# A change to a kernel

A Trainium2 kernel in Tile. Each change is traced through the code before it is run; then its result is given, and at the end why.

## The inputs

From the reference program:

~~~python
D_MODEL = 1024
BATCH = 1
SEQ = 512
DEPTH = 1
MEM_LEN = 256
N_HEADS_MLA = 8
QK_NOPE_DIM = 64
QK_ROPE_DIM = 32
QK_HEAD_DIM = QK_NOPE_DIM + QK_ROPE_DIM
V_HEAD_DIM = 64
Q_LORA_RANK = 3 * D_MODEL // 8
KV_LORA_RANK = D_MODEL // 4
MLA_WIDTH = N_HEADS_MLA * V_HEAD_DIM
CONV_WIDTH = D_MODEL // 2
CONV_K = 3
N_HEADS_MEM = 4
MEM_HEAD_DIM = 128
MEM_WIDTH = N_HEADS_MEM * MEM_HEAD_DIM
N_BRANCH = 3
ROPE_BASE = 10000.0
Q_BLOCK = 128
EPS = 1e-6
IN_SIZES = (Q_LORA_RANK, KV_LORA_RANK, QK_ROPE_DIM,
            CONV_WIDTH, CONV_WIDTH, CONV_WIDTH,
            MEM_WIDTH,
            MLA_WIDTH, CONV_WIDTH, MEM_WIDTH,
            N_BRANCH * D_MODEL)
IN_WIDTH = sum(IN_SIZES)
DEPTH_2 = 2
N_MIXERS = 2
SB_HEADS = 16
SB_HEAD_DIM = D_MODEL // SB_HEADS
HG_EXPAND = 128
HG_HEADS = D_MODEL // HG_EXPAND
HG_KEY_DIM = HG_EXPAND
HG_VAL_DIM = D_MODEL // HG_HEADS
HG_CHUNK = 64
D_FF = 4 * D_MODEL
N_SB = (DEPTH_2 + N_MIXERS - 1) // N_MIXERS
def setup_inputs(seed=0):
    out = dict(first_inputs(seed))
    for name, value in second_inputs(seed + 1).items():
        if name != "x":
            out[name + "_2"] = value
    return out
def setup_inputs(seed=0):
    import zlib
    import numpy as np
    out = dict(_drawn_inputs(seed))
    spreads = {}
    factors = {'b_gate': 4.455,
     'q_norm_g': 8.0,
     'kv_norm_g': 8.0,
     'q_head_g': 8.0,
     'k_head_g': 8.0,
     'mem_norm_g': 8.0,
     'mem_q_g': 8.0,
     'mem_k_g': 8.0,
     'norm_gains_2': 3.165,
     'sb_q_gain_2': 8.0,
     'sb_k_gain_2': 8.0,
     'hg_norm_gain_2': 8.0}
    for name, (base, spread) in spreads.items():
        noise = np.random.default_rng([zlib.crc32(name.encode()), seed]).standard_normal(out[name].shape)
        drawn = base * np.exp(spread * noise) if base else spread * noise
        out[name] = __import__('jax').numpy.asarray(drawn.astype(out[name].dtype))
    for name, factor in factors.items():
        out[name] = (out[name] * factor).astype(out[name].dtype)
    return out
~~~

## The kernel

This version passes the check below. Parts that the changes do not touch are left out, as marked.

~~~python
import numpy as np
import concourse.bass as bass
import concourse.tile as tile
from concourse import mybir
F32 = mybir.dt.float32
F32R = mybir.dt.float32r
I32 = mybir.dt.int32
AF = mybir.ActivationFunctionType
ALU = mybir.AluOpType
AX = mybir.AxisListType
PSUM = bass.MemoryType.PSUM
S = 512
D = 1024
SBSTEP = 6500
HGSTEP = 15600
HGLEAD = 4000
SBLEAD = 7000
B1STEP = 9600
B1LEAD = 4000
NT = 4
EPS = 1e-6
MAGIC = float(0x5F3759DF)
O_Q, O_KV, O_PE, O_CB, O_CC, O_CU, O_QM, O_GA, O_GC, O_GM, O_R = np.cumsum(
    [0, 384, 256, 32, 512, 512, 512, 512, 512, 512, 512]
).tolist()
FILL1 = ("qm0 N0 qm1 N1 cc0 qm2 N2 cu0 qm3 N3 cb0 A0 B0 cc1 cu1 B1 A1 cb1 B2 cc2 B3 A2 cu2 B4 cb2 B5 A3 cc3 "
         "B6 cu3 B7 cb3 ga0").split()
def plan():
    p = []
    for i in range(2):
        p.append((("kv", i), 1024))
    p.append((("pe",), 512))
    for i in range(3):
        p.append((("ql", i), 1024))
    for h in range(4):
        p.append((("mk", h), 1024))
    for c in range(4):
        p.append((("mv", c), 1024))
    p.append((("v",), 1024))
    p.append((("kn",), 1024))
    for tok in FILL1:
        if tok[0] == "A":
            p.append((("uq", int(tok[1])), 768))
        elif tok[0] not in "NB":
            p.append(((tok[:2], int(tok[2])), 1024))
    for b in ("ga", "gc", "gm"):
        for i in range(4):
            if (b, i) != ("ga", 0):
                p.append(((b, i), 1024))
    for f in range(8):
        for b in range(3):
            p.append((("r", b, f), 1024))
        p.append((("ba", f), 1024))
        p.append((("bm", f), 512))
    for f in range(8):
        p.append((("wo", f), 1024))
    p += [(("sv", 0, c), 1024) for c in range(4)]
    p += [(("sk", 0), 1024), (("sq", 0), 1024)]
    p += [(("sv", 1, c), 1024) for c in range(4)]
    for pr in range(1, 8):
        p.append((("sk", pr), 1024))
        p.append((("sq", pr), 1024))
    for f in range(8):
        p.append((("so", f), 1024))
    p += plan_mlp(0)
    p += [(("hi", 0, c), 1024) for c in range(4)]
    p += [(("hf", 0), 1024), (("hq", 0), 1024)]
    p += [(("hi", 1, c), 1024) for c in range(4)]
    for h in range(1, 8):
        p += [(("hf", h), 1024), (("hq", h), 1024), (("hg", h - 1), 1024)]
    p.append((("hg", 7), 1024))
    for f in range(8):
        p.append((("ho", f), 1024))
    p += plan_mlp(1)
    return p
def plan_mlp(l):
    p = []
    def w1(q):
        for j in range(8):
            p.append((("w1", l, q, j), 1024))
    def w2(q):
        for f in range(8):
            p.append((("w2", l, q, f), 1024))
# ... lines 84 to 92 left out
def chunk_data(name, I):
    kind = name[0]
    def colblock(w, cols):
        b = w[:, cols]
        nk = b.shape[0] // 128
        return b.reshape(nk, 128, -1).transpose(1, 0, 2).reshape(128, -1)
    def sl(o):
        return slice(o, o + 128)
# ... lines 101 to 105 left out
    if kind == "pe":
        r = np.arange(32)
        return colblock(win, O_PE + np.concatenate([r, (r + 16) % 32]))
    for k, o in (("cb", O_CB), ("cc", O_CC), ("cu", O_CU), ("qm", O_QM), ("ga", O_GA), ("gc", O_GC), ("gm", O_GM)):
        if kind == k:
            return colblock(win, sl(o + 128 * name[1]))
# ... lines 112 to 162 left out
PV = {}
def _pv(name, n):
    PV[name] = (sum(c for _, c in PV.values()), n)
# ... lines 166 to 169 left out
NPV = sum(c for _, c in PV.values())
CST = {"id": (0, 128), "mask": (128, 128), "sel2": (256, 2), "invf": (258, 1), "turn": (259, 1), "sgn": (260, 1),
       "hpi": (261, 1)}
NCST = 262
def layout(I):
    I = {k: np.asarray(v) for k, v in I.items()}
    A = {}
# ... lines 177 to 180 left out
    def cols(v):
        return v.reshape(-1, 128).T
# ... lines 183 to 207 left out
    c[64:, 258] = np.tile(inv, 4)
# ... lines 209 to 220 left out
class Build:
    def __init__(self, tc, A, out, stages=("b1", "sb", "m0", "hg", "m1"), dbg=None):
        self.tc, self.nc, self.A, self.out = tc, tc.nc, A, out
        self.stages = stages
        self.dbg = dbg or {}
        self.pe = 0.0
        self.fill = None
        self.done = set()
        self.uid = 0
    def t(self, pool, shape, dt, tag, **kw):
        self.uid += 1
        return pool.tile(list(shape), dt, tag=tag, name=f"{tag}_{self.uid}", **kw)
    def gap(self, ns):
        if self.fill is None:
            return
        end = self.pe + ns
        while self.pe < end and self.fill is not None:
            if self.step() == "wait":
                break
    def pace(self, target):
        while self.fp < target and self.fill is not None:
            if self.step() == "wait":
                break
    def begin(self, fill):
        self.fill, self.fp = fill, 0.0
    def step(self):
        pe = self.pe
        try:
            return next(self.fill)
        except StopIteration:
            self.fill = None
        finally:
            self.fp += self.pe - pe
    def until(self, tag):
        while tag not in self.done:
            yield "wait"
    def need(self, tag):
        while tag not in self.done:
            assert self.fill is not None, tag
            assert self.step() != "wait", tag
    def drain(self):
        while self.fill is not None:
            assert self.step() != "wait"
    def mm(self, out, lhsT, rhs, start=True, stop=True):
        n = rhs.free_size()
        if lhsT.dtype == F32R:
            self.pe += max(213, n / 2.4) if n < 512 else 216
        else:
            self.pe += max(214, n * 4 / 2.4)
        self.nc.tensor.matmul(out, lhsT=lhsT, rhs=rhs, start=start, stop=stop)
    def mm3(self, out, wh, wl, xh, xl, first, last):
        self.mm(out, wh, xh, first, False)
        self.mm(out, wh, xl, False, False)
        self.mm(out, wl, xh, False, last)
    def w_init(self, pool):
        self.plan = plan()
        self.woff = np.concatenate([[0], np.cumsum([128 * c for _, c in self.plan])]).tolist()
        self.wpool = pool
        self.wraw, self.wsp, self.wq = {}, {}, []
        self.wpos = self.wend = 0
    def w_dma(self, i):
        if i >= len(self.plan) or i in self.wraw or i >= self.wlimit:
            return
        c = self.plan[i][1]
        r = self.t(self.wpool, [128, 1024], F32, "wraw")
        o = self.woff[i]
        self.nc.sync.dma_start(r[:, 0:c], self.A["wall"][o:o + 128 * c].rearrange("(p c) -> p c", p=128))
        self.wraw[i] = r
# ... lines 289 to 296 left out
        def piece(a):
            z = slice(a, min(a + 512, c))
            self.nc.scalar.copy(hi[:, z], r[:, z])
            self.nc.vector.tensor_tensor(lo[:, z], r[:, z], hi[:, z].bitcast(F32), op=ALU.subtract)
# ... lines 301 to 303 left out
    def w_piece(self, upto=None):
        while self.wq and (upto is None or self.wq[0][0] <= upto):
            self.wq.pop(0)[1]()
            if upto is None:
                break
    def w_seek(self, name):
        self.wpos = [n for n, _ in self.plan].index(name)
    def w_get(self, name, ahead=2):
        i = self.wpos
        assert self.plan[i][0] == name, (self.plan[i][0], name)
        self.wpos += 1
        self.w_dma(i)
        self.w_split(i)
        self.w_piece(i)
        for j in range(1, 4):
            self.w_dma(i + j)
        for j in range(1, ahead + 1):
            self.w_split(i + j)
        self.wraw.pop(i, None)
        return self.wsp.pop(i)
    def proj(self, ps, name, xh, xl, off=0, w=None, rows=128):
        if w is None:
            w = self.w_get(name)
        wh, wl = w
        nk = len(xh)
        for k in range(nk):
            o = off + k * rows
            self.mm3(ps, wh[:, o:o + rows], wl[:, o:o + rows], xh[k], xl[k], k == 0, k == nk - 1)
            if k % 2 == 0:
                self.w_piece()
            yield
    def run(self, g):
        for _ in g:
            pass
    def rsqrt(self, v, n):
        g = self.nc.gpsimd
        P = self.cp
# ... lines 341 to 352 left out
    def ssq_mm(self, ps, col, sq, rows=128, rhs=None, ntok=4, step=1, r0=0):
        if rhs is None:
            rhs = self.ones[r0:r0 + rows]
        n = rhs.shape[1]
        for t in range(ntok):
            o = ps[:, col + t:col + t + 1] if n == 1 else ps[:, col + t:col + t + 4 * n - 3:4]
            self.mm(o, sq[r0:r0 + rows, t * 128:(t + 1) * 128], rhs)
    def bcast(self, f, n=4):
        ps = self.t(self.pp, [128, S], F32, "r")
        for t in range(n):
            self.mm(ps[:, t * 128:(t + 1) * 128], f[:, t:t + 1].to_broadcast([128, 128]), self.idn)
        return ps
    def norm_factor(self, acc, n, ntok=4, tag="a"):
        ps = self.t(self.pp, [128, 16], F32, "r")
        self.ssq_mm(ps, 0, acc, ntok=ntok)
        return self.factor_from(ps[:, 0:ntok], n, ntok, tag)
    def factor_from(self, ps, n, w, tag):
        v = self.t(self.cp, [128, 32], F32, "rq_v")[:, 0:w]
        self.nc.vector.tensor_scalar(v, ps, 1.0 / n, EPS, op0=ALU.mult, op1=ALU.add)
        y = self.rsqrt(v, w)
        a = self.t(self.cp, [128, w], F32, tag)
        self.nc.gpsimd.tensor_copy(a, y)
        return a
    def factor_with(self, ps, c, n, w, tag):
        v = self.t(self.cp, [128, 32], F32, "rq_v")[:, 0:w]
        c2 = self.t(self.cp, [128, 32], F32, "rq_c")[:, 0:w]
        self.nc.gpsimd.tensor_tensor(c2, c, c, op=ALU.mult)
        self.nc.vector.tensor_tensor(v, ps, c2, op=ALU.mult)
        self.nc.gpsimd.tensor_scalar(v, v, 1.0 / n, EPS, op0=ALU.mult, op1=ALU.add)
        y = self.rsqrt(v, w)
        a = self.t(self.cp, [128, w], F32, tag)
        self.nc.gpsimd.tensor_tensor(a, y, c, op=ALU.mult)
        return a
    def split(self, pool, src, th, tl, scale=None):
        n = src.free_size()
        p = src.shape[0]
        hi = self.t(pool, [128, S], F32R, th)
        lo = self.t(pool, [128, S], F32R, tl)
        self.split_into(hi[0:p, 0:n], lo[0:p, 0:n], src, scale)
        return hi, lo
    def split_into(self, hi, lo, src, scale=None):
        nc = self.nc
        if scale is None:
            nc.scalar.copy(hi, src)
            nc.vector.tensor_tensor(lo, src, hi.bitcast(F32), op=ALU.subtract)
        else:
            nc.scalar.activation(hi, src, AF.Identity, scale=scale)
            nc.vector.scalar_tensor_tensor(lo, src, scale, hi.bitcast(F32), op0=ALU.mult, op1=ALU.subtract)
    def pvc(self, name, i=0):
        o = PV[name][0] + i
        return self.pv[:, o:o + 1]
    def prep_h(self, k, x, g):
        nc = self.nc
        self.HH[k], self.HL[k] = self.split(self.hp, x, "hh", "hl", scale=g)
        if k == 0:
            self.acc = self.t(self.hp, [128, S], F32, "acc")
            nc.scalar.activation(self.acc, x, AF.Square)
        else:
            sq = self.t(self.q, [128, S], F32, "sq")
            nc.scalar.activation(sq, x, AF.Square)
            nc.vector.tensor_tensor(self.acc, self.acc, sq, op=ALU.add)
    def build(self):
        tc, nc = self.tc, self.nc
        with tc.tile_pool(name="const", bufs=1) as cpool, tc.tile_pool(name="w", bufs=3) as wpool, \
                tc.tile_pool(name="h", bufs=1) as hp, tc.tile_pool(name="cmp", bufs=2) as cp, \
                tc.tile_pool(name="ps", bufs=1, space=PSUM) as pp, tc.manual_schedule(engines={mybir.EngineType.PE, mybir.EngineType.SP}):
# ... lines 419 to 423 left out
            class PP:
                def tile(_, shape, dt, tag, name):
                    return pp.tile(shape, dt, tag=tag, name=name, bufs=bufs[tag])
            self.pp = PP()
            hb = {"hh": 8, "hl": 8, "acc": 1}
            class HP:
                def tile(_, shape, dt, tag, name):
                    return hp.tile(shape, dt, tag=tag, name=name, bufs=hb[tag])
# ... lines 432 to 435 left out
            self.w_seek(first[self.stages[0]])
            nxt = order.index(self.stages[-1]) + 1
            self.wlimit = len(self.plan)
            if nxt < 5:
                self.wlimit = [n for n, _ in self.plan].index(first[order[nxt]])
            if self.stages[0] == "b1":
                self.block1()
            else:
                self.xpool = tc.alloc_tile_pool(name="x", bufs=1)
                self.X = []
                tp = tc.alloc_tile_pool(name="tp", bufs=2, side="right")
                class TP:
                    def tile(_, shape, dt, tag, name):
                        return tp.tile(shape, dt, tag=tag, name=name, bufs=2)
# ... lines 450 to 465 left out
            self.xpool.release()
    def end_x(self, f, ps, nxt):
        nc = self.nc
        nc.vector.tensor_tensor(self.X[f], self.X[f], ps, op=ALU.add)
        self.emit_x(f, nxt)
    def emit_x(self, f, nxt):
        last = {0: "b1", 1: "sb", 2: "m0", 3: "hg", 4: "m1"}[nxt]
        if self.stages[-1] == last:
            self.nc.sync.dma_start(self.out[f], self.X[f])
        else:
            self.prep_h(f, self.X[f], self.pvc("gn", 8 * nxt + f))
    def consts(self):
        nc, C = self.nc, self.cpool
# ... lines 479 to 490 left out
    def cc(self, name):
        o = CST[name][0]
        return self.cst[:, o:o + 1]
    def block1(self):
        tc, nc = self.tc, self.nc
        r2 = tc.alloc_tile_pool(name="r2k", bufs=12, side="right")
        a1 = tc.alloc_tile_pool(name="a1", bufs=1, side="right")
        p = tc.alloc_tile_pool(name="p1a", bufs=1, side="right")
        self.p = p
        self.r2 = r2
        bufs = {"p": 8, "pth": 2, "ptl": 2, "qh": 2, "ql": 2, "kh": 2, "kl": 2, "qc": 2, "sq": 2,
                "tmp": 3, "dg": 8, "lath": 5, "latl": 5}
        class P1:
            def tile(_, shape, dt, tag, name):
                return p.tile(shape, dt, tag=tag, name=name, bufs=bufs.get(tag, 1))
# ... lines 506 to 520 left out
        for k in range(8):
            self.HH[k], self.HL[k] = self.split(self.hp, xs[k], "hh", "hl", scale=self.pvc("g1", k))
            if k == 0:
                ws = [self.w_get(n, 0) for n in (("kv", 0), ("kv", 1), ("pe",))]
            for (wh, wl), ps in zip(ws, pss):
                m = 64 if ps is pss[2] else 128
                o = slice(k * m, k * m + m)
                self.mm3(ps[0:m], wh[:, o], wl[:, o], self.HH[k], self.HL[k], k == 0, k == 7)
        self.acc = self.t(self.hp, [128, S], F32, "acc")
        g = nc.gpsimd
        for k in range(8):
            sq = self.acc if k == 0 else self.t(q, [128, S], F32, "p")
            g.tensor_tensor(sq, xs[k], xs[k], op=ALU.mult)
            if k:
# ... lines 535 to 537 left out
        def latent(i, ps, gname, hl, ll, sqa):
            hi, lo = self.split(q, ps, "lath", "latl", scale=self.pvc(gname, i))
            hl.append(hi)
            ll.append(lo)
            sq = self.t(q, [128, S], F32, "p")
            nc.scalar.activation(sq, ps, AF.Square)
            if sqa is None:
                return sq
            g.tensor_tensor(sqa, sqa, sq, op=ALU.add)
            return sqa
# ... lines 548 to 551 left out
        ps = pss[2]
# ... lines 553 to 563 left out
        for i in range(3):
            ps = self.t(self.pp, [128, S], F32, "pj")
            self.run(self.proj(ps, ("ql", i), self.HH, self.HL))
            sq_q = latent(i, ps, "qlg", self.qlh, self.qll, sq_q)
            if i == 0:
# ... lines 569 to 579 left out
        for c in range(4):
# ... lines 581 to 588 left out
            if c:
                g.tensor_tensor(msq, msq, sq, op=ALU.add)
            else:
                msq = sq
        g.tensor_tensor(msq[:, 0:256], msq[:, 0:256], msq[:, 256:512], op=ALU.add)
        mkr, psr = [], None
        mks = []
        for h in range(4):
            ps = self.t(self.pp, [128, S], F32, "pj")[:, 0:256]
            self.run(self.proj(ps, ("mk", h), mh, ml))
            if h % 2 == 0:
                mkr.append(self.t(q, [128, S], F32, "qc"))
# ... lines 601 to 641 left out
        for t in range(4):
# ... lines 643 to 651 left out
            if t < 2:
# ... lines 653 to 655 left out
                nc.vector.tensor_tensor(mkr[t], mkr[t], psb, op=ALU.mult)
        self.mk = [self.split(q, m, "kh", "kl") for m in mkr]
        wk = self.w_get(("kn",))
        pss = []
        for pr, tg in enumerate(("s", "s", "t", "t")):
            ps = self.t(self.pp, [128, S], F32, tg)
            self.run(self.proj(ps, None, kvh, kvl, off=256 * pr, w=wk))
            pss.append(ps)
        self.kn, sqs = [], []
        for pr in range(4):
            kn = self.t(q, [128, S], F32, "lath" if pr < 2 else "latl")
            nc.scalar.activation(kn, pss[pr], AF.Identity, scale=self.pvc("khn"))
            self.kn.append(kn)
            sq = self.t(q, [128, S], F32, "p")
            nc.scalar.activation(sq, pss[pr], AF.Square)
            sqs.append(sq)
        def kn_norm():
            psr = self.t(self.pp, [128, 32], F32, "r")
            for pr in range(4):
                self.ssq_mm(psr, 8 * pr, sqs[pr], rhs=self.sel2)
            v = self.t(self.cp, [128, 32], F32, "rq_v")
            c2 = self.t(self.cp, [128, 4], F32, "ckv2")
            g.tensor_tensor(c2, self.ckv, self.ckv, op=ALU.mult)
            v3 = v.rearrange("p (h t) -> p h t", t=4)
            nc.vector.tensor_tensor(v3, psr.rearrange("p (h t) -> p h t", t=4),
                                    c2.unsqueeze(1).to_broadcast([128, 8, 4]), op=ALU.mult)
            g.tensor_tensor(v3, v3, self.pe2.unsqueeze(1).to_broadcast([128, 8, 4]), op=ALU.add)
            g.tensor_scalar(v, v, 1.0 / 96, EPS, op0=ALU.mult, op1=ALU.add)
            y = self.rsqrt(v, 32).rearrange("p (h t) -> p h t", t=4)
            self.fn = self.t(q, [128, 8, 4], F32, "mlafn")
            g.tensor_tensor(self.fn, y, self.ckv.unsqueeze(1).to_broadcast([128, 8, 4]), op=ALU.mult)
            self.fr = self.t(q, [128, 8, 4], F32, "mlafr")
            g.tensor_tensor(self.fr, y, self.a.unsqueeze(1).to_broadcast([128, 8, 4]), op=ALU.mult)
        self.oraw = {}
        self.begin(self.fill1(kn_norm))
        self.need(("N", 0))
        f0 = self.fp + B1LEAD
        out = None
        P, o = [], None
        for n in range(13):
            P2, sc = [], None
            if n < 12:
                self.need(("N", n) if n < 4 else ("B", n - 4))
                sc = self.soft_scores(n, P2)
            if n > 0:
                h = n - 1
                if h < 4 or h % 2 == 0:
                    o = self.t(self.r2, [128, S], F32, "r2")
                out = self.soft_out(h, P, o)
            for i in range(4):
                if sc is not None:
                    next(sc)
                    self.pace(f0 + B1STEP * (n + (2 * i + 1) / 8))
                if out is not None:
                    next(out)
                    self.pace(f0 + B1STEP * (n + (2 * i + 2) / 8))
            if sc is not None:
                self.done.add(("scored", n - 4))
            if out is not None:
                for _ in out:
                    pass
                self.done.add(("out", n - 5))
                if h < 4:
                    self.oraw["m", h] = o
                else:
                    self.oraw["a", (h - 4) // 2] = o
            P = P2
        print('fp',f0,self.fp)
        self.drain()
        p.release()
        xp = tc.alloc_tile_pool(name="x", bufs=1)
        self.xpool = xp
        self.X = []
        for k in range(8):
            x = self.t(xp, [128, S], F32, f"x{k}")
            nc.sync.dma_start(x, self.A["xT"][k])
            self.X.append(x)
        p = tc.alloc_tile_pool(name="p1b", bufs=1, side="right")
        bufs2 = {"oh": 12, "ol": 12, "rs": 4, "tmp": 4, "yl": 8, "sq": 1}
        class P2:
            def tile(_, shape, dt, tag, name):
                return p.tile(shape, dt, tag=tag, name=name, bufs=bufs2.get(tag, 1))
        q = self.q = P2()
        OH, OL = {}, {}
        for b, br in (("ga", "a"), ("gc", "c"), ("gm", "m")):
            for i in range(4):
                if (b, i) == ("ga", 0):
                    ps = self.ga0
                else:
                    ps = self.t(self.pp, [128, S], F32, "pj")
                    self.run(self.proj(ps, (b, i), self.HH, self.HL))
                gt = self.t(q, [128, S], F32, "tmp")
                nc.vector.tensor_tensor(gt, ps, self.Ab, op=ALU.mult)
                sg = self.t(q, [128, S], F32, "tmp")
                nc.scalar.activation(sg, gt, AF.Sigmoid)
                o = self.oraw.pop((br, i))
                nc.vector.tensor_tensor(o, o, gt, op=ALU.mult)
                nc.vector.tensor_tensor(o, o, sg, op=ALU.mult)
                OH[br, i], OL[br, i] = self.split(q, o, "oh", "ol")
        YH, YL = [], []
        def branches():
            for f in range(8):
                sig = []
                for b in range(3):
                    ps = self.t(self.pp, [128, S], F32, "pj")
                    self.run(self.proj(ps, ("r", b, f), self.HH, self.HL))
                    gt = self.t(q, [128, S], F32, "tmp")
                    nc.vector.tensor_tensor(gt, ps, self.Ab, op=ALU.mult)
# ... lines 764 to 767 left out
                for b, br in enumerate("acm"):
                    ps = self.t(self.pp, [128, S], F32, "pj")
                    if b == 2:
                        wa = self.w_get(("bm", f))
                    self.run(self.proj(ps, None, [OH[br, i] for i in range(4)], [OL[br, i] for i in range(4)],
                                       off=512 * (b % 2), w=wa))
                    nc.vector.tensor_tensor(sig[b], sig[b], ps, op=ALU.mult)
# ... lines 775 to 780 left out
                YL.append(lo)
                self.done.add(("y", f))
        branches()
        self.begin(self.out_first("wo", YH, YL, "y"))
        self.drain()
        self.out_rest("wo", YH, YL, 0)
# ... lines 787 to 789 left out
    def rope_table(self, q):
        nc = self.nc
        v = nc.vector
        pi = self.t(q, [128, S], I32, "tmp")
        nc.sync.dma_start(pi[64:128], self.A["pos"].partition_broadcast(64) if False else
                          self.A["pos"].to_broadcast([64, S]))
        ang = self.t(q, [128, S], F32, "tmp")[64:128]
        k = self.t(q, [128, S], F32, "tmp")[64:128]
        v.tensor_copy(ang, pi[64:128])
        v.tensor_scalar(ang, ang, self.cc("invf")[64:128], None, op0=ALU.mult)
        v.tensor_scalar(k, ang, float(np.float32(1 / (2 * np.pi))), self.cc("turn")[64:128], op0=ALU.mult, op1=ALU.add)
        v.tensor_scalar(k, k, 12582912.0, None, op0=ALU.add)
        v.tensor_scalar(k, k, 12582912.0, None, op0=ALU.subtract)
        c1 = 6.28125
        c2 = float(np.round((2 * np.pi - c1) * 2**20) / 2**20)
        c3 = float(2 * np.pi - c1 - c2)
        for c in (c1, c2, c3):
            v.scalar_tensor_tensor(ang, k, -c, ang, op0=ALU.mult, op1=ALU.add)
        v.tensor_scalar(ang, ang, self.cc("hpi")[64:128], None, op0=ALU.add)
        v.tensor_scalar(ang, ang, 3.1415925, -3.1415925, op0=ALU.min, op1=ALU.max)
        nc.scalar.activation(self.CS[64:128], ang, AF.Sin, scale=self.cc("sgn")[64:128])
        nc.gpsimd.memset(self.CS[0:64], 1.0)
    def v_hl(self, pool, ps, scale, tag, nh, tile_=None, h0=0):
        nc = self.nc
        if tile_ is None:
            tile_ = self.t(pool, [128, nh, 2, 64], F32R, tag)
        src = ps.rearrange("p (h d) -> p h d", d=64)
        n = src.shape[1]
        hi, lo = tile_[:, h0:h0 + n, 0, :], tile_[:, h0:h0 + n, 1, :]
        nc.scalar.activation(hi, src, AF.Identity, scale=scale)
        nc.vector.scalar_tensor_tensor(lo, src, scale, hi.bitcast(F32), op0=ALU.mult, op1=ALU.subtract)
        return tile_
    def fill1(self, kn_norm):
        nc, q = self.nc, self.q
        g = nc.gpsimd
        st = {}
        self.QK = {}
        def unit(n):
            kind, i = n[:2], int(n[2])
            ps = self.t(self.pp, [128, S], F32, "pj")
            yield from self.proj(ps, (kind, i), self.HH, self.HL)
            if kind == "cc":
                st["cc"] = self.t(q, [128, S], F32, "cvc")
                nc.vector.tensor_tensor(st["cc"], ps, self.Ab, op=ALU.mult)
            elif kind == "cu":
                z = self.t(q, [128, S + 2], F32, "cvz")
                g.memset(z[:, 0:1], 0.0)
                g.memset(z[:, S + 1:S + 2], 0.0)
                nc.vector.tensor_tensor(z[:, 1:S + 1], ps, self.Ab, op=ALU.mult)
                g.tensor_tensor(z[:, 1:S + 1], z[:, 1:S + 1], st["cc"], op=ALU.mult)
                o = self.t(self.r2, [128, S], F32, "r2")
                nc.vector.tensor_scalar(o, z[:, 0:S], self.pvc("cw", i), self.pvc("cb", i), op0=ALU.mult, op1=ALU.add)
                for j in (1, 2):
                    nc.vector.scalar_tensor_tensor(o, z[:, j:j + S], self.pvc("cw", 4 * j + i), o, op0=ALU.mult, op1=ALU.add)
                st["o"] = o
            elif kind == "cb":
                t = self.t(q, [128, S], F32, "cvc")
                nc.vector.tensor_tensor(t, ps, self.Ab, op=ALU.mult)
                g.tensor_tensor(st["o"], st["o"], t, op=ALU.mult)
                self.oraw["c", i] = st["o"]
            elif kind == "qm":
                sq = self.t(q, [128, S], F32, "sq")
                nc.scalar.activation(sq, ps, AF.Square)
                if i > 1:
                    yield from self.until(("scored", i - 6))
                st["sq", i] = sq
                st["qm", i] = self.split(q, ps, "qh", "ql", scale=self.pvc("mqg"))
            else:
                self.ga0 = ps
            yield
        def qm_norm(i):
            psr = self.t(self.pp, [128, 16], F32, "r")
            self.ssq_mm(psr, 0, st["sq", i])
            f = self.factor_with(psr[:, 0:4], self.a, 128, 4, "qmfac")
            fs = self.t(self.cp, [128, 4], F32, "qmfs")
            g.tensor_scalar(fs, f, 128.0 ** -0.5, None, op0=ALU.mult)
            z = slice(256 * (i % 2), 256 * (i % 2) + 256)
            self.QK[i] = st["qm", i] + tuple(k[:, z] for k in self.mk[i // 2]) + (fs,)
            self.done.add(("N", i))
            yield
        def prep_a(pr):
            w = self.w_get(("uq", pr))
            for e in range(2):
                ps = self.t(self.pp, [128, S], F32, "pj")
                yield from self.proj(ps, None, self.qlh, self.qll, off=384 * e, w=w)
                qc = self.t(q, [128, S], F32, "qc")
                nc.vector.scalar_tensor_tensor(qc, ps, self.pvc("qhg"), self.CS, op0=ALU.mult, op1=ALU.mult)
                sq = self.t(q, [128, S], F32, "sq")
                nc.scalar.activation(sq[0:96], ps[0:96], AF.Square)
                st["qc", e] = qc
                st["sqq", e] = sq
                yield
            psr = self.t(self.pp, [128, 16], F32, "r")
            for e in range(2):
                self.ssq_mm(psr, 4 * e, st["sqq", e], rows=96)
                yield
            cq2 = self.t(self.cp, [128, 8], F32, "rq_cc")
            g.tensor_copy(cq2.rearrange("p (h t) -> p h t", t=4), self.cq.unsqueeze(1).to_broadcast([128, 2, 4]))
            f = self.factor_with(psr[:, 0:8], cq2, 96, 8, "mlaf")
            fq = self.t(self.cp, [128, 8], F32, "mlafq")
            g.tensor_scalar(fq, f, 96.0 ** -0.5, None, op0=ALU.mult)
            st["fq"] = fq
            yield
        def prep_b(h):
            e = h % 2
            yield from self.until(("scored", h - 2))
            qhl = self.split(q, st["qc", e], "qh", "ql")
            ex = self.t(q, [128, 4, 2, 64], F32, "tmp")
            nc.scalar.copy(ex[:, :, 0, :], self.fn[:, h].unsqueeze(2).to_broadcast([128, 4, 64]))
            nc.scalar.copy(ex[:, :, 1, :], self.fr[:, h].unsqueeze(2).to_broadcast([128, 4, 64]))
            nc.scalar.copy(self.kraw[e][0:64], self.kn[h // 2][64 * e:64 * e + 64])
            yield
            psb = self.t(self.pp, [128, S], F32, "r")
            for t in range(4):
                self.mm(psb[:, t * 128:(t + 1) * 128], ex[:, t].rearrange("p a b -> p (a b)"), self.idn)
            kf = self.t(q, [128, S], F32, "tmp")
            nc.vector.tensor_tensor(kf, self.kraw[e], psb, op=ALU.mult)
            self.QK[4 + h] = qhl + self.split(q, kf, "kh", "kl") + (st["fq"][:, 4 * e:4 * e + 4],)
            self.done.add(("B", h))
            yield
        for n in FILL1:
            if n[0] == "N":
                yield from qm_norm(int(n[1]))
                if n == "N1":
                    kn_norm()
            elif n[0] == "A":
                yield from prep_a(int(n[1]))
            elif n[0] == "B":
                yield from prep_b(int(n[1]))
            else:
                yield from unit(n)
    def soft_scores(self, n, P):
        nc, q = self.nc, self.q
        qh, ql, kh, kl, fac = self.QK.pop(n)
        w = kh.free_size()
        mx = self.t(self.cp, [128, 4], F32, "mx")
        nb = self.t(self.cp, [128, 4], F32, "nb")
        rs = self.t(self.cp, [128, 4], F32, "rs")
        for i in range(4):
            t = slice(i * 128, (i + 1) * 128)
            c = slice(i, i + 1)
            ps = self.t(self.pp, [128, S], F32, "s")[:, 0:w]
            self.mm(ps, qh[:, t], kh, True, False)
            self.mm(ps, qh[:, t], kl, False, False)
            self.mm(ps, ql[:, t], kh, False, True)
            nc.vector.tensor_reduce(mx[:, c], ps, axis=AX.X, op=ALU.max)
            nc.vector.scalar_tensor_tensor(nb[:, c], mx[:, c], -1.0, fac[:, c], op0=ALU.mult, op1=ALU.mult)
            e = self.t(q, [128, S], F32, "p")[:, 0:w]
            nc.scalar.activation(e, ps, AF.Exp, scale=fac[:, c], bias=nb[:, c], accum_out=rs[:, c])
            nc.vector.reciprocal(rs[:, c], rs[:, c])
            dg = self.t(q, [128, 128], F32, "dg")
            nc.gpsimd.tensor_scalar(dg, self.idn, rs[:, c], None, op0=ALU.mult)
            P.append((e, dg))
            yield
    def soft_out(self, n, P, o):
        nc, q = self.nc, self.q
        psv = self.t(self.pp, [128, S], F32, "pv")
        nk = P[0][0].free_size() // 128
        for j in range(nk):
            ps = self.t(self.pp, [128, S], F32, "t")
            for i, (e, dg) in enumerate(P):
                self.mm(ps[:, i * 128:(i + 1) * 128], e[:, j * 128:(j + 1) * 128], dg)
            ph, pl = self.split(q, ps, "pth", "ptl")
            yield
            if n < 4:
# ... lines 955 to 958 left out
                if j == 0:
                    yield
            else:
                v = self.V[j][:, n - 4].rearrange("p a b -> p (a b)")
                self.mm(psv, v, ph, j == 0, False)
                self.mm(psv, v, pl, False, j == 3)
        if n < 4:
            nc.scalar.copy(o, psv)
            yield
        else:
            b = 64 * (n % 2)
            tmp = self.t(q, [128, S], F32, "tmp")
# ... lines 971 to 989 left out
    def sb(self):
        tc, nc = self.tc, self.nc
        p = tc.alloc_tile_pool(name="psb", bufs=1, side="right")
        bufs = {"oh": 8, "ol": 8, "qf": 2, "qh": 2, "ql": 2, "kf": 2, "kh": 2, "kl": 2, "kr": 1, "sq": 2,
                "A": 6, "ath": 2, "atl": 2, "tmp": 2}
        class P:
            def tile(_, shape, dt, tag, name):
                return p.tile(shape, dt, tag=tag, name=name, bufs=bufs.get(tag, 1))
        q = self.q = P()
        self.st = st = {}
        V = [self.t(q, [128, 16, 2, 64], F32R, f"v{t}") for t in range(4)]
# ... lines 1001 to 1003 left out
        def vpart(hf, tags):
            self.tok_major([("sv", hf, c) for c in range(4)], tags,
                           lambda t, ps: self.v_hl(q, ps, st["a2"][:, t:t + 1], None, 16, tile_=V[t], h0=8 * hf))
# ... lines 1007 to 1009 left out
        OH, OL = [], []
        QK, FQ = {}, {}
        def fill():
            late = None
            for pr in range(8):
                ps = self.t(self.pp, [128, S], F32, "pj")
                for k, _ in enumerate(self.proj(ps, ("sk", pr), self.HH, self.HL)):
                    yield
                    if k == 2 and late:
# ... lines 1019 to 1023 left out
                nc.scalar.activation(sqk, ps, AF.Square)
                if pr > 1:
                    yield from self.until(("sbend", pr - 2))
                ps = self.t(self.pp, [128, S], F32, "pj")
                for k, _ in enumerate(self.proj(ps, ("sq", pr), self.HH, self.HL)):
                    yield
                    if k == 1:
# ... lines 1031 to 1036 left out
                    if k == 6:
                        psb = self.t(self.pp, [128, S], F32, "r")
                        for t in range(4):
                            self.mm(psb[:, t * 128:(t + 1) * 128], ex[:, t].rearrange("p a b -> p (a b)"), self.idn)
                        kf = self.t(q, [128, 256], F32, "kf")
                        kh = self.t(q, [128, S], F32R, "kh")
                        kl = self.t(q, [128, S], F32R, "kl")
                        for i, kk in enumerate((kf, kr[:, 256:512])):
                            c_ = slice(256 * i, 256 * i + 256)
                            nc.vector.tensor_tensor(kk, kr[:, c_], psb[:, c_], op=ALU.mult)
                            self.split_into(kh[:, c_], kl[:, c_], kk)
                        yield
                sqq = self.t(q, [128, S], F32, "sq")
# ... lines 1050 to 1054 left out
                self.split_into(qh, ql, ps[:, 256:512], scale=self.pvc("sqg"))
                QK[pr] = (qf, qh, ql, kf, kh, kl)
                def late(pr=pr, sqq=sqq):
                    psr = self.t(self.pp, [128, 8], F32, "r")
                    self.ssq_mm(psr, 0, sqq, rhs=self.sel2)
                    f = self.factor_with(psr, self.aa, 64, 8, "sbf")
                    fq = self.t(self.cp, [128, 8], F32, "sbfq")
                    nc.gpsimd.tensor_scalar(fq, f, 0.125, None, op0=ALU.mult)
                    fm = self.t(self.cp, [128, 8], F32, "sbfm")
                    nc.gpsimd.tensor_scalar(fm, f, -0.125, None, op0=ALU.mult)
                    FQ[pr] = (fq, fm)
                    self.done.add(("sb", pr))
                yield
            late()
            yield
            yield from self.out_first("so", OH, OL, "o")
        self.begin(fill())
        while 0 not in QK:
            self.step()
        vpart(1, ["t", "t", "s", "pv"])
        f0 = self.fp + SBLEAD
        out = None
        A, o = [], None
        for h in range(17):
            if h < 16 and h % 2 == 0:
                self.need(("sb", h // 2))
            A2 = []
            sc = self.sb_scores(h, QK[h // 2], FQ[h // 2], scan, A2) if h < 16 else None
            if h > 0:
                if h % 2:
                    o = self.t(q, [128, S], F32, "tmp")
                out = self.sb_out(h - 1, V, A, o)
            for i in range(4):
                if sc is not None:
                    next(sc)
                    self.pace(f0 + SBSTEP * (h + (2 * i + 1) / 8))
                if out is not None:
                    next(out)
                    self.pace(f0 + SBSTEP * (h + (2 * i + 2) / 8))
            if sc is not None and h % 2:
                self.done.add(("sbend", h // 2))
            if out is not None:
                for _ in out:
                    pass
                if h % 2 == 0:
                    hi, lo = self.split(q, o, "oh", "ol")
                    OH.append(hi)
                    OL.append(lo)
                    self.done.add(("o", h // 2 - 1))
            A = A2
        self.drain()
        self.out_rest("so", OH, OL, 1)
        p.release()
    def out_first(self, nm, OH, OL, tag):
        ws = [self.w_get((nm, f), 1) for f in range(2)]
        pss = [self.t(self.pp, [128, S], F32, "pj") for _ in range(2)]
        for k in range(8):
            yield from self.until((tag, k))
            for (wh, wl), ps in zip(ws, pss):
                c = slice(k * 128, (k + 1) * 128)
                self.mm3(ps, wh[:, c], wl[:, c], OH[k], OL[k], k == 0, k == 7)
                self.w_piece()
                yield
        self.first = pss
    def out_rest(self, nm, OH, OL, nxt):
        for f in range(2):
            self.end_x(f, self.first[f], nxt)
        for f in range(2, 8):
            ps = self.t(self.pp, [128, S], F32, "pj")
            self.run(self.proj(ps, (nm, f), OH, OL))
            self.end_x(f, ps, nxt)
    def sb_scores(self, h, QK, F, scan, A):
        nc, q = self.nc, self.q
        e = h % 2
        qf, qh, ql, kf, kh, kl = QK
        fq, fm = F
        r = slice(64 * e, 64 * e + 64)
        for i in range(4):
            w = 128 * (i + 1)
            ps = self.t(self.pp, [128, S], F32, "s")[:, 0:w]
            if i < 2:
                self.mm(ps, qf[r, i * 128:(i + 1) * 128], kf[r, 0:w], True, False)
            else:
                t = slice((i - 2) * 128, (i - 1) * 128)
                self.mm(ps, qh[r, t], kh[r, 0:w], True, False)
                self.mm(ps, qh[r, t], kl[r, 0:w], False, False)
                self.mm(ps, ql[r, t], kh[r, 0:w], False, False)
            self.mm(ps[:, i * 128:w], self.idr, self.maskr, False, True)
            c = 4 * e + i
# ... lines 1144 to 1146 left out
            be = self.t(q, [128, S], F32, "A")[:, 0:w]
            nc.scalar.activation(be, ps, AF.Sigmoid, scale=fq[:, c:c + 1])
            nc.vector.tensor_tensor_scan(sy[:, ::-1], sy[:, ::-1], sy[:, ::-1], 1.0, op0=ALU.mult, op1=ALU.bypass)
            nc.vector.tensor_tensor(be, be, sc[:, S - w + 1:S + 1], op=ALU.mult)
# ... lines 1151 to 1170 left out
    def sb_av(self, psv, h, V, j, ah, al):
        v = V[j][:, h].rearrange("p a b -> p (a b)")
        self.mm(psv[:, j * 128:512], v, ah, j == 0, False)
        self.mm(psv[:, j * 128:512], v, al, False, j == 3)
    def mlp(self, l):
        tc, nc = self.tc, self.nc
        p = tc.alloc_tile_pool(name=f"pm{l}", bufs=1, side="right")
        bufs = {"ah": 16, "al": 16, "r": 2, "s": 2, "y": 8, "sq": 1}
        class P:
            def tile(_, shape, dt, tag, name):
                return p.tile(shape, dt, tag=tag, name=name, bufs=bufs.get(tag, 1))
        q = self.q = P()
        AH, AL, Y = {}, {}, {}
        st = {}
        def z(qq):
            AH[qq], AL[qq] = [], []
            for j in range(8):
                ps = self.t(self.pp, [128, S], F32, "pj")
                self.run(self.proj(ps, ("w1", l, qq, j), self.HH, self.HL))
                r = self.t(q, [128, S], F32, "r")
                nc.scalar.activation(r, ps, AF.Relu)
                s = self.t(q, [128, S], F32, "s")
                nc.vector.tensor_tensor(s, r, r, op=ALU.mult)
                hi, lo = self.split(q, s, "ah", "al")
                AH[qq].append(hi)
                AL[qq].append(lo)
# ... lines 1197 to 1201 left out
                if qq == 0 and j == 4:
                    psb = self.bcast(st["a2"])
                    st["A2"] = self.t(q, [128, S], F32, "A2")
                    nc.scalar.copy(st["A2"], psb)
        def y(qq):
            for f in range(8):
                ps = self.t(self.pp, [128, S], F32, "pj")
                self.run(self.proj(ps, ("w2", l, qq, f), AH[qq], AL[qq]))
                if qq == 0:
                    Y[f] = self.t(q, [128, S], F32, "y")
                    nc.scalar.copy(Y[f], ps)
                elif qq < 3:
                    nc.vector.tensor_tensor(Y[f], Y[f], ps, op=ALU.add)
                    if qq == 2:
                        nc.vector.tensor_tensor(Y[f], Y[f], st["A2"], op=ALU.mult)
                        nc.vector.tensor_tensor(self.X[f], self.X[f], Y[f], op=ALU.add)
                else:
                    t = self.t(q, [128, S], F32, "r")
                    nc.vector.tensor_tensor(t, st["A2"], ps, op=ALU.mult)
                    nc.vector.tensor_tensor(self.X[f], self.X[f], t, op=ALU.add)
                    self.emit_x(f, 2 + 2 * l)
# ... lines 1223 to 1231 left out
    def hg(self):
        tc, nc = self.tc, self.nc
        p = tc.alloc_tile_pool(name="phg", bufs=1, side="right")
        bufs = {"oh": 8, "ol": 8, "tmp": 3, "f": 2, "qk": 2, "ft": 2, "dgs": 2, "s23": 2, "sch": 2, "scl": 2, "on": 2}
        class P:
            def tile(_, shape, dt, tag, name):
                return p.tile(shape, dt, tag=tag, name=name, bufs=bufs.get(tag, 1))
        q = self.q = P()
        self.st = st = {}
# ... lines 1241 to 1255 left out
        VH = [self.t(q, [128, D], F32R, f"vh{t}") for t in range(2)]
        VL = [self.t(q, [128, D], F32R, f"vl{t}") for t in range(2)]
        VF = [self.t(q, [128, D], F32, f"vf{t}") for t in range(2)]
        def post(hf):
            def f(t, ps):
                c = slice(512 * hf, 512 * hf + 512)
                if t < 2:
                    self.split_into(VH[t][:, c], VL[t][:, c], ps, scale=st["a2"][:, t:t + 1])
                else:
                    nc.scalar.activation(VF[t - 2][:, c], ps, AF.Identity, scale=st["a2"][:, t:t + 1])
            return f
        def vpart(hf, tags):
            self.tok_major([("hi", hf, c) for c in range(4)], tags, post(hf))
# ... lines 1269 to 1272 left out
        OH, OL = [], []
        R = {}
        def gunit(h):
            ps = self.t(self.pp, [128, S], F32, "pj")
            yield from self.proj(ps, ("hg", h), self.HH, self.HL)
            ga = self.t(q, [128, S], F32, "tmp")
            nc.vector.tensor_tensor(ga, ps, Ab, op=ALU.mult)
            sg = self.t(q, [128, S], F32, f"sg{h % 2}")
            nc.scalar.activation(sg, ga, AF.Sigmoid)
            R["sg", h] = sg
            self.done.add(("hgg", h))
            yield
        def fill():
            for h in range(8):
# ... lines 1287 to 1299 left out
                F = [f]
# ... lines 1301 to 1325 left out
        f0 = self.fp + HGLEAD
# ... lines 1327 to 1345 left out
    def hg_levels(self, h, R, sc):
        nc = self.nc
        qk, F = R.pop(("qk", h))
        Q, K = qk[:, 0], qk[:, 1]
# ... lines 1350 to 1364 left out
        def update(l):
            b = 1 << l
            fv = F[l].rearrange("p (n two) -> p n two", two=2)
            n = 256 // b
            q3 = Q.rearrange("p (n two b) -> p n two b", two=2, b=b)[:, :, 1]
            k3 = K.rearrange("p (n two b) -> p n two b", two=2, b=b)[:, :, 0]
            nc.vector.tensor_tensor(q3, q3, fv[:, :, 0].unsqueeze(2).to_broadcast([128, n, b]), op=ALU.mult)
            nc.vector.tensor_tensor(k3, k3, fv[:, :, 1].unsqueeze(2).to_broadcast([128, n, b]), op=ALU.mult)
# ... lines 1373 to 1377 left out
        ps = self.t(self.pp, [128, S], F32, "s")
# ... lines 1379 to 1384 left out
        ps = self.t(self.pp, [128, S], F32, "s")
# ... lines 1386 to 1407 left out
        on = self.t(q, [128, S], F32, "on")
        nc.scalar.activation(on, pso, AF.Identity, scale=self.pvc("hgg"))
# ... lines 1410 to 1416 left out
        nc.vector.tensor_tensor(on, on, sg, op=ALU.mult)
# ... lines 1418 to 1420 left out
        nc.vector.tensor_tensor(on, on, psb, op=ALU.mult)
# ... lines 1422 to 1428 left out
_ARRAYS = ["wall", "xT", "memT", "pos", "pv", "cst", "msk"]
def kernel(**inputs):
# ... lines 1431 to 1435 left out
    aps = {n: nc.dram_tensor(f"in_{n}_dram", a.shape, mybir.dt.from_np(a.dtype), kind="ExternalInput").ap()
           for n, a in arrays.items()}
    out = nc.dram_tensor("out_0_dram", (8, 128, S), F32, kind="ExternalOutput").ap()
# ... lines 1439 to 1444 left out
~~~

## The check

Each version is built for the chip and then run in the instruction-level simulator with its race detector on. The run must end, and the outputs must be finite and agree with the reference within bounds. A version can fail by a data race, a semaphore race, a deadlock, NaN or inf, wrong values, a read of memory that it has not written, or a refusal by the build. The simulator fills memory that was never written with NaN and refuses most reads of bytes that still belong to an earlier tile. Tile gives a tile its slot at its first write; tiles of one tag take their slots in the order in which the code first writes them, while other ready work may be reordered; a deadlock over slots is found when the kernel is built.

## Change 1, to the kernel above

~~~diff
--- before.py
+++ after.py
@@ -23,8 +23,7 @@
 O_Q, O_KV, O_PE, O_CB, O_CC, O_CU, O_QM, O_GA, O_GC, O_GM, O_R = np.cumsum(
     [0, 384, 256, 32, 512, 512, 512, 512, 512, 512, 512]
 ).tolist()
-FILL1 = ("qm0 N0 qm1 N1 cc0 qm2 N2 cu0 qm3 N3 cb0 A0 B0 cc1 cu1 B1 A1 cb1 B2 cc2 B3 A2 cu2 B4 cb2 B5 A3 cc3 "
-         "B6 cu3 B7 cb3 ga0").split()
+FILL1 = ("qm0 qm1 cc0 qm2 cu0 qm3 A0 cb0 cc1 A1 cu1 cb1 cc2 A2 cu2 cb2 cc3 A3 cu3 cb3 ga0").split()
 def plan():
     p = []
     for i in range(2):
@@ -687,15 +686,17 @@
             self.fr = self.t(q, [128, 8, 4], F32, "mlafr")
             g.tensor_tensor(self.fr, y, self.a.unsqueeze(1).to_broadcast([128, 8, 4]), op=ALU.mult)
         self.oraw = {}
-        self.begin(self.fill1(kn_norm))
-        self.need(("N", 0))
+        self.begin(self.fill1())
+        self.need(("qm", 0))
+        self.run(self.prep_head(0))
+        kn_norm()
         f0 = self.fp + B1LEAD
         out = None
         P, o = [], None
         for n in range(13):
             P2, sc = [], None
+            nxt = self.prep_head(n + 1) if n < 11 else iter(())
             if n < 12:
-                self.need(("N", n) if n < 4 else ("B", n - 4))
                 sc = self.soft_scores(n, P2)
             if n > 0:
                 h = n - 1
@@ -706,6 +707,7 @@
                 if sc is not None:
                     next(sc)
                     self.pace(f0 + B1STEP * (n + (2 * i + 1) / 8))
+                    next(nxt, None)
                 if out is not None:
                     next(out)
                     self.pace(f0 + B1STEP * (n + (2 * i + 2) / 8))
@@ -720,7 +722,7 @@
                 else:
                     self.oraw["a", (h - 4) // 2] = o
             P = P2
-        print('fp',f0,self.fp)
+        print('fp',f0,self.fp,n)
         self.drain()
         p.release()
         xp = tc.alloc_tile_pool(name="x", bufs=1)
@@ -819,7 +821,7 @@
         nc.scalar.activation(hi, src, AF.Identity, scale=scale)
         nc.vector.scalar_tensor_tensor(lo, src, scale, hi.bitcast(F32), op0=ALU.mult, op1=ALU.subtract)
         return tile_
-    def fill1(self, kn_norm):
+    def fill1(self):
         nc, q = self.nc, self.q
         g = nc.gpsimd
         st = {}
@@ -854,10 +856,13 @@
                     yield from self.until(("scored", i - 6))
                 st["sq", i] = sq
                 st["qm", i] = self.split(q, ps, "qh", "ql", scale=self.pvc("mqg"))
+                self.done.add(("qm", i))
             else:
                 self.ga0 = ps
             yield
         def qm_norm(i):
+            self.need(("qm", i))
+            yield
             psr = self.t(self.pp, [128, 16], F32, "r")
             self.ssq_mm(psr, 0, st["sq", i])
             f = self.factor_with(psr[:, 0:4], self.a, 128, 4, "qmfac")
@@ -865,13 +870,14 @@
             g.tensor_scalar(fs, f, 128.0 ** -0.5, None, op0=ALU.mult)
             z = slice(256 * (i % 2), 256 * (i % 2) + 256)
             self.QK[i] = st["qm", i] + tuple(k[:, z] for k in self.mk[i // 2]) + (fs,)
-            self.done.add(("N", i))
             yield
         def prep_a(pr):
             w = self.w_get(("uq", pr))
             for e in range(2):
                 ps = self.t(self.pp, [128, S], F32, "pj")
                 yield from self.proj(ps, None, self.qlh, self.qll, off=384 * e, w=w)
+                if pr:
+                    yield from self.until(("B", 2 * pr - 2 + e))
                 qc = self.t(q, [128, S], F32, "qc")
                 nc.vector.scalar_tensor_tensor(qc, ps, self.pvc("qhg"), self.CS, op0=ALU.mult, op1=ALU.mult)
                 sq = self.t(q, [128, S], F32, "sq")
@@ -888,36 +894,31 @@
             f = self.factor_with(psr[:, 0:8], cq2, 96, 8, "mlaf")
             fq = self.t(self.cp, [128, 8], F32, "mlafq")
             g.tensor_scalar(fq, f, 96.0 ** -0.5, None, op0=ALU.mult)
-            st["fq"] = fq
+            st["fq", pr] = fq
+            self.done.add(("A", pr))
             yield
         def prep_b(h):
             e = h % 2
-            yield from self.until(("scored", h - 2))
+            self.need(("A", h // 2))
             qhl = self.split(q, st["qc", e], "qh", "ql")
             ex = self.t(q, [128, 4, 2, 64], F32, "tmp")
             nc.scalar.copy(ex[:, :, 0, :], self.fn[:, h].unsqueeze(2).to_broadcast([128, 4, 64]))
             nc.scalar.copy(ex[:, :, 1, :], self.fr[:, h].unsqueeze(2).to_broadcast([128, 4, 64]))
             nc.scalar.copy(self.kraw[e][0:64], self.kn[h // 2][64 * e:64 * e + 64])
+            self.done.add(("B", h))
             yield
             psb = self.t(self.pp, [128, S], F32, "r")
             for t in range(4):
                 self.mm(psb[:, t * 128:(t + 1) * 128], ex[:, t].rearrange("p a b -> p (a b)"), self.idn)
             kf = self.t(q, [128, S], F32, "tmp")
             nc.vector.tensor_tensor(kf, self.kraw[e], psb, op=ALU.mult)
-            self.QK[4 + h] = qhl + self.split(q, kf, "kh", "kl") + (st["fq"][:, 4 * e:4 * e + 4],)
-            self.done.add(("B", h))
-            yield
+            self.QK[4 + h] = qhl + self.split(q, kf, "kh", "kl") + (st["fq", h // 2][:, 4 * e:4 * e + 4],)
+            yield
+        self.qm_norm, self.prep_b = qm_norm, prep_b
         for n in FILL1:
-            if n[0] == "N":
-                yield from qm_norm(int(n[1]))
-                if n == "N1":
-                    kn_norm()
-            elif n[0] == "A":
-                yield from prep_a(int(n[1]))
-            elif n[0] == "B":
-                yield from prep_b(int(n[1]))
-            else:
-                yield from unit(n)
+            yield from (prep_a(int(n[1])) if n[0] == "A" else unit(n))
+    def prep_head(self, n):
+        return self.qm_norm(n) if n < 4 else self.prep_b(n - 4)
     def soft_scores(self, n, P):
         nc, q = self.nc, self.q
         qh, ql, kh, kl, fac = self.QK.pop(n)
~~~

### Trace

1. The diff, hunk by hunk.
 - `FILL1` loses its N and B tokens and is reordered; `plan()` follows it, so the weight order changes.
 - The prologue runs `prep_head(0)` and `kn_norm()` in the main stream (PSUM tag "r").
 - The head loop makes `nxt = self.prep_head(n + 1)` and advances it once per `i`, after the first `pace`; the old `need` is gone.
 - The print gains `n`.
 - `fill1` loses its argument.
 - `unit` adds `("qm", i)` to `done`.
 - `qm_norm` needs that flag and yields early.
 - `prep_a` waits on `("B", 2 * pr - 2 + e)` before writing tag "qc", stores `st["fq", pr]` and marks `("A", pr)`.
 - `prep_b` needs `("A", h // 2)` in place of `until(("scored", h - 2))`, and marks B before its matmuls.
 - The dispatch loop shrinks, and `prep_head` picks between the two preparers.

2. Weight order. Does `w_get` still meet its assertion? `plan()` turns A tokens into "uq" and the rest into their unit names, in `FILL1` order. Only the fill calls `w_get` while the head loop runs, so the order agrees. This closes.

3. Are operands ready before `QK.pop(n)`? `qm_norm` and `prep_b` each have two parts, run at `i` = 0 and 1 of trip n-1, and the second part sets `self.QK`. For n = 0, `self.run` completes it. For n = 11, `prep_head(11)` is `prep_b(7)`, run in trip 10. This closes.

4. Can `need` meet a "wait" and assert? qm2 waits for ("scored", -4), added at the end of trip 0, and is needed in trip 1. qm3 waits for -3, added at the end of trip 1, and is needed in trip 2. A1 waits for B0 (trip 3) and B1 (trip 4), and is needed by `prep_b(2)` in trip 5. A3 waits for B4 and B5 (trips 7 and 8), and is needed in trip 9. No assertion fires.

5. SBUF tags with two slots. "qh": `prep_b(0)` in trip 3 takes the slot of qm2, whose scores were emitted in trip 2; `prep_b(1)` in trip 4 takes qm3's. "kh": b0 replaces `mk[0]`, read in trips 0 and 1; b1 replaces `mk[1]`, read in trips 2 and 3. "qc": A1 waits for B0 and B1, each marked after the split that reads `st["qc", e]`. "mlafq": A2's value follows B3 in trip 6, while A0's was last read in trip 5. "sq": A0's second tile takes qm3's slot, read by N3 in trip 2 at `i` = 1, so the fill's position there must be known; step 6 gives it.

6. Fill positions, in the code's own nanoseconds, counted from the end of qm0. A unit is 8 × 3 × 216 = 5184; an A projection is 3 × 3 × 216 = 1944; one `ssq_mm` is 4 × 214 = 856. `f0` is at 4000.
 - qm1 ends at 5184, cc0 at 10368, qm2 at 15552, cu0 at 20736, qm3 at 25920.
 - A0's projections end at 29808 and its two sums of squares at 31520.
 - cb0 ends at 36704 and cc1 at 41888.
 - A1's projections end at 43832 and 45776, and its sums of squares at 46632 and 47488.
 In trip 2 at `i` = 1 the target is 4000 + 9600 × 2.375 = 26800, so the fill stops at 27216, inside A0's first projection. The "sq" question closes, and N3's own "r" tile meets no open one.

7. PSUM tag "r". How many slots has it? The `bufs` line is left out, but the printed code bounds it. The four `kn` projections hold two "s" and two "t" tiles at once before any is read; `out_first` holds two "pj"; "pv" needs at least one and "r" at least one. These are full [128, 512] fp32 tiles of 2 KiB, one bank each, and the Trainium skill gives 8 banks per partition. 2 + 2 + 2 + 1 + 1 = 8, so "r" has exactly one slot.

8. Can an "r" tile be opened while another is open? `prep_a` opens `psr`, and in `for e in range(2): self.ssq_mm(...); yield` it yields twice before `factor_with` reads it. Previously `prep_b` and `qm_norm` ran inside the same fill generator, so their "r" tiles could not fall between these yields. Now `prep_b`'s `psb` is written from the main stream at `next(nxt, None)`. A pause in that window must be looked for.

9. Trip 4 by hand, with `nxt` = `prep_b(1)`.
 - `i` = 0, first target 4000 + 9600 × 4.125 = 43600: steps of 648 from 41888 reach 43832. `next(nxt)` finds A0 done, performs the split and marks B1.
 - `i` = 0, second target 44800: the "qc" step costs 0 (B0 is done), then 44480 and 45128.
 - `i` = 1, first target 4000 + 9600 × 4.375 = 46000: 45776 is short; the next step passes `until(("B", 1))`, writes qc and sq and yields at 45776; the next step writes `psr` with `ssq_mm(psr, 0, ...)` and reaches 46632. The pace stops there.
 - `next(nxt)` then creates `psb` with tag "r" and emits its four matmuls.
 `psr` still lacks its second `ssq_mm` and its read in `factor_with`.

10. What does this do to slots? `psr` took the sole "r" slot at its first matmul. `psb`'s first matmul needs that slot, which is released only after all accesses to `psr`. Those include the second `ssq_mm`, which the code emits later on the tensor engine. The `manual_schedule` line names PE, which fixes that engine in code order, so the later matmul cannot be moved ahead. The first `psb` matmul waits for `psr`'s release, and that release waits for a matmul behind it.

11. Do earlier differences shift the count? `fp` grows only inside `step`, so the main stream's matmuls do not alter it. Trips 0 to 3 meet no "wait", because qm2 and qm3 end beyond their previous trips' targets (15552 > 13600, 25920 > 23200). The `need` calls stop on the same step boundaries. The margins at trip 4, 224 below and 632 above 46000, are ample.

12. Weighing. Weight order, QK readiness and the SBUF slots hold. The partly left-out lines of `soft_out` do not affect the cycle. The single "r" bank is opened by A1 and asked for again by `prep_b(1)` before A1 finishes, with the tensor engine in code order. The forecast is a slot deadlock, found at build, certain on every schedule that keeps PE order.

Verdict before the run: it deadlocks (chance of passing: 5 in 100).

### Result

The version deadlocked.

~~~text
DeadlockException: Deadlock detected!
Tile cvz_590_2485 (needed by I-2486, InstMemset from kernel.py::838) is waiting for a slot of tag 'cvz' of pool 'p1a' (bufs=1); all of that tag's slots are held by cvz_473_2041.
Tile rq_cc_667_2790 (needed by I-2791, InstTensorCopy from kernel.py::893) is waiting for a slot of tag 'rq_cc' of pool 'cmp' (bufs=2); all of that tag's slots are held by rq_cc_448_1941, rq_cc_554_2353.
Tile qh_479_2060 (needed by I-2062, InstTensorCopy from kernel.py::395) is waiting for a slot of tag 'qh' of pool 'p1a' (bufs=2); all of that tag's slots are held by qh_385_1699, qh_425_1860.
Tile r_441_1912 (needed by I-1913, InstMatmult from kernel.py::269) is waiting for a slot of tag 'r' of pool 'ps' (bufs=1); all of that tag's slots are held by r_440_1907.
Tile whi_477_2053 (needed by I-2058, InstTensorCopy from kernel.py::298) is waiting for a slot of tag 'whi' of pool 'w' (bufs=3); all of that tag's slots are held by whi_402_1760, whi_415_1825, whi_458_1972.
Tile wraw_528_2253 (needed by I-2254, InstDMACopy from kernel.py::286) is waiting for a slot of tag 'wraw' of pool 'w' (bufs=3); all of that tag's slots are held by wraw_457_1970, wraw_476_2051, wraw_501_2149.
If the tiles on a line above must be live at the same time, raise bufs= for their tag or give some of them another tag.
  line 1440, in kernel: with _tile.TileContext(nc) as tc:
~~~

## Trying a fix

Steps 9 and 10 found this. The message's `r_441_1912` is their `psb`, waiting at I-1913 on line 269; `r_440_1907`, holding `bufs=1`, is A1's `psr`. `prep_a` must reach `factor_with` without pausing; eight banks leave no second slot.

~~~diff
--- before.py
+++ after.py
@@ -889,5 +889,4 @@
             for e in range(2):
                 self.ssq_mm(psr, 4 * e, st["sqq", e], rows=96)
-                yield
             cq2 = self.t(self.cp, [128, 8], F32, "rq_cc")
             g.tensor_copy(cq2.rearrange("p (h t) -> p h t", t=4), self.cq.unsqueeze(1).to_broadcast([128, 2, 4]))
~~~

Both sums of squares and `factor_with` now fall in one step of the fill, so no `psb` can be emitted while `psr` is open. Every printed user of "r" in the head loop is then atomic. A1 moves from 45776 to 47488 in one step; the waits on B and the needs for A keep their trips. The "qh", "kh", "qc" and "mlafq" slots still turn over in order. The risk left lies in left-out lines. Chance of passing: 88 in 100.

The patched version passed the check.

The run confirms that with the `yield` gone the build finds an order and the check passes; on a chip the patched version was not run. The patch cures the fault: both sums and `factor_with` are emitted in one step of the fill. It gives up two pauses in each `prep_a`, the one between the sums and the one before `factor_with`, and keeps the rest of the change. The other five lines of the message name instructions numbered after I-1913, and the same deletion clears them. The try's "eight banks leave no second slot" rests on step 7's count of banks; the message's `bufs=1` confirms that the tag had one slot.

## Why change 1 failed

Two rules decide it: a tag with one slot hands it on only after all accesses to the tile that holds it, and `manual_schedule` keeps PE in code order. Before the change the same `yield` stood there, but `prep_a`, `prep_b`, `qm_norm` and `kn_norm` ran inside one fill generator, so none of their other tiles of that tag could fall between.

On a chip. The build stops while the instructions are being ordered, so no program exists and nothing reaches a chip.

The trace in hindsight. The forecast of a deadlock was right. Step 9 decided it, with 8 and 10.

Step 11 is false in one number: "15552 > 13600". In trip 0 `out` is None, so the second `pace` never runs and the last target is 4000 + 9600 × 7/8 = 12400. The conclusion stands, since 15552 exceeds that too.

The trace named no second fault, and the patched version showed none.

To carry over. When preparation work moves out of a paced generator into the main stream, check each `yield` that lies between the first write and the last access of a tile, and run the pacing by hand to see whether the tiles of its tag that both streams hold open there can outnumber the tag's slots.
